# A change to a kernel

A Trainium2 kernel in Tile. Each change is traced through the code before it is run; then its result is given, and at the end why.

## The inputs

From the reference program:

~~~python
D_MODEL = 1024
BATCH = 1
SEQ = 256
DEPTH = 2
N_MIXERS = 2
ATTN_HEADS = 16
ATTN_HEAD_DIM = D_MODEL // ATTN_HEADS
ROT_DIM = ATTN_HEAD_DIM // 4
ROPE_THETA = 500000.0
MOBA_BLOCK = 256
MOBA_TOPK = 3
Q_CHUNK = 64
MLSTM_HEADS = 8
MLSTM_QK_DIM = D_MODEL // (2 * MLSTM_HEADS)
MLSTM_V_DIM = D_MODEL // MLSTM_HEADS
MLSTM_CHUNK = 64
GATE_SOFTCAP = 15.0
MLSTM_IN_WIDTH = 2 * MLSTM_HEADS * MLSTM_QK_DIM + MLSTM_HEADS * MLSTM_V_DIM + D_MODEL + 2 * MLSTM_HEADS
D_FF = ((8 * D_MODEL + 3 * 256 - 1) // (3 * 256)) * 256
RMS_EPS = 1e-6
kernel_name = "hybrid_moba_mlstm_swiglu"
_drawn_inputs = setup_inputs
def setup_inputs(seed: int = 0) -> dict:
    key = jax.random.key(seed)
    ks = jax.random.split(key, 16)
    n_attn = (DEPTH + 1) // 2
    n_mlstm = DEPTH // 2
    out_scale = (2 * DEPTH) ** -0.5
    def dense(k, shape, fan_in, scale=1.0):
        return jax.random.normal(k, shape, jnp.float32) * (scale * fan_in ** -0.5)
    def gain(k, shape):
        return 1.0 + 0.02 * jax.random.normal(k, shape, jnp.float32)
    x = jax.random.normal(ks[0], (BATCH, SEQ, D_MODEL), jnp.float32)
    attn_norm = gain(ks[1], (n_attn, D_MODEL))
    attn_w_qkv = dense(ks[2], (n_attn, D_MODEL, 3 * D_MODEL), D_MODEL)
    attn_w_o = dense(ks[3], (n_attn, D_MODEL, D_MODEL), D_MODEL, out_scale)
    mlstm_norm = gain(ks[4], (n_mlstm, D_MODEL))
    mlstm_w_in = dense(ks[5], (n_mlstm, D_MODEL, MLSTM_IN_WIDTH), D_MODEL)
    i_bias = 0.1 * jax.random.normal(ks[6], (n_mlstm, MLSTM_HEADS), jnp.float32)
    f_bias = (jnp.linspace(3.0, 6.0, MLSTM_HEADS, dtype=jnp.float32)[None, :]
              + 0.1 * jax.random.normal(ks[7], (n_mlstm, MLSTM_HEADS), jnp.float32))
    mlstm_b_gates = jnp.concatenate([i_bias, f_bias], axis=-1)
    mlstm_head_norm = gain(ks[8], (n_mlstm, D_MODEL))
    mlstm_w_out = dense(ks[9], (n_mlstm, D_MODEL, D_MODEL), D_MODEL, out_scale)
    ffn_norm = gain(ks[10], (DEPTH, D_MODEL))
    ffn_w_gate_up = dense(ks[11], (DEPTH, D_MODEL, 2 * D_FF), D_MODEL)
    ffn_w_down = dense(ks[12], (DEPTH, D_FF, D_MODEL), D_FF, out_scale)
    final_norm = gain(ks[13], (D_MODEL,))
    return {"x": x, "attn_norm": attn_norm, "attn_w_qkv": attn_w_qkv, "attn_w_o": attn_w_o,
            "mlstm_norm": mlstm_norm, "mlstm_w_in": mlstm_w_in, "mlstm_b_gates": mlstm_b_gates,
            "mlstm_head_norm": mlstm_head_norm, "mlstm_w_out": mlstm_w_out,
            "ffn_norm": ffn_norm, "ffn_w_gate_up": ffn_w_gate_up, "ffn_w_down": ffn_w_down,
            "final_norm": final_norm}
def setup_inputs(seed=0):
    import zlib
    import numpy as np
    out = dict(_drawn_inputs(seed))
    spreads = {}
    factors = {'attn_norm': 8.0,
     'mlstm_norm': 4.339,
     'mlstm_head_norm': 8.0,
     'ffn_norm': 4.773,
     'final_norm': 2.739}
    for name, (base, spread) in spreads.items():
        noise = np.random.default_rng([zlib.crc32(name.encode()), seed]).standard_normal(out[name].shape)
        drawn = base * np.exp(spread * noise) if base else spread * noise
        out[name] = __import__('jax').numpy.asarray(drawn.astype(out[name].dtype))
    for name, factor in factors.items():
        out[name] = (out[name] * factor).astype(out[name].dtype)
    return out
~~~

## The kernel

This version passes the check below. Parts that the changes do not touch are left out, as marked.

~~~python
from contextlib import ExitStack
import concourse.bass as bass
import concourse.tile as tile
from concourse import mybir
from concourse._compat import with_exitstack
F32 = mybir.dt.float32
F32R = mybir.dt.float32r
BF16 = mybir.dt.bfloat16
AF = mybir.ActivationFunctionType
ALU = mybir.AluOpType
PSUM = bass.MemoryType.PSUM
P = 128
S = 256
NF = 8
# ... lines 15 to 23 stand in the diff
def unit_names():
# ... lines 25 to 31 stand in the diff
        for j in range(4, NJ):
            while nd <= j - LAG and j >= 6:
                n.append((f"d{l}", nd // 2, nd % 2))
# ... lines 35 to 43 stand in the diff
    nc = tc.nc
    names = unit_names()
    index = {n: i for i, n in enumerate(names)}
    const = ctx.enter_context(tc.tile_pool(name="const", bufs=1))
    raw_pool = ctx.enter_context(tc.tile_pool(name="raw", bufs=RAW))
    w_pool = ctx.enter_context(tc.tile_pool(name="wsplit", bufs=8))
    xp = ctx.enter_context(tc.tile_pool(name="xp", bufs=1))
    sm = ctx.enter_context(tc.tile_pool(name="small", bufs=2))
    ps_pool = ctx.enter_context(tc.tile_pool(name="ps", bufs=4, space=PSUM))
    acc_pool = ctx.enter_context(tc.tile_pool(name="acc", bufs=4, space=PSUM))
    ctx.enter_context(tc.manual_schedule(engines={mybir.EngineType.PE}))
# ... lines 55 to 61 stand in the diff
    for _ in range(WARM):
        nc.tensor.matmul(wps[:, 0:S], lhsT=warm[:, 0:P], rhs=warm, start=True, stop=True)
    dummy = const.tile([P, 1], F32, name="dummy")
# ... lines 65 to 101 stand in the diff
        prefetch(c + 1 + look)
        return split[c]
    tcos = tab_t[:, C_COS:C_COS + S]
    tsin = tab_t[:, C_SIN:C_SIN + S]
    amask = tab_t[:, C_AMASK:C_AMASK + S]
    ident = tab_t[:, C_ID:C_ID + P]
    meancol = const.tile([P, 1], F32, name="meancol")
# ... lines 109 to 111 left out
    def mm(o, lhsT, rhs, start, stop):
        nc.tensor.matmul(o, lhsT=lhsT, rhs=rhs, start=start, stop=stop, skip_group_check=True)
    def mm3(o, a, b, start, stop):
        mm(o, a[0], b[0], start, False)
        mm(o, a[0], b[1], False, False)
        mm(o, a[1], b[0], False, stop)
    class Norm:
        def __init__(self, col):
            self.col = col
# ... lines 121 to 126 stand in the diff
            nc.vector.scalar_tensor_tensor(out=self.l[:, f], in0=X[:, f], scalar=wc,
                                           in1=self.h[:, f].bitcast(F32), op0=ALU.mult, op1=ALU.subtract)
        def square(self, f):
            if self.ssum is None:
                self.ssum = sm.tile([P, S], F32, name="ssum", tag="ssum", bufs=1)
                nc.gpsimd.tensor_mul(self.ssum, X[:, f], X[:, f])
            else:
                sq = sm.tile([P, S], F32, name="sq", tag="sq")
                nc.gpsimd.tensor_mul(sq, X[:, f], X[:, f])
                nc.gpsimd.tensor_add(self.ssum, self.ssum, sq)
        def mean(self):
            ms = acc_tile()
            for t in range(2):
                mm(ms[:, t:t + 1], self.ssum[:, t * P:(t + 1) * P], meancol, True, True)
            self.r = sm.tile([P, 2], F32, name="r", tag="r")
            nc.vector.tensor_scalar(self.r, ms[:, 0:2], EPS, None, op0=ALU.add)
            nc.gpsimd.tensor_tensor(out=self.r, in0=self.r, in1=mhalf, op=ALU.pow)
        def rows(self):
            pb = acc_tile()
            for t in range(2):
                nc.tensor.transpose(pb[:, t * P:(t + 1) * P], self.r[:, t:t + 1].to_broadcast([P, P]), ident)
            self.R = sm.tile([P, S], F32, name="R", tag="R")
            nc.scalar.copy(self.R, pb[:, 0:S])
        def R2(self):
            return self.R.unsqueeze(1).to_broadcast([P, 2, S])
        def x(self, f):
# ... lines 153 to 212 stand in the diff
    fin = {}
    def final_part(b):
        xs = X[:, 2 * b:2 * b + 2].rearrange("p f t -> p (f t)")
        if b in (0, 3):
            fin[b] = sm.tile([P, 512], F32, name="fss", tag=f"fss{b}", bufs=1)
            nc.scalar.activation(fin[b], xs, AF.Square)
        else:
            sq = sm.tile([P, 512], F32, name="fsq", tag="fsq", bufs=1)
# ... lines 221 to 224 left out
        ms = ps_tile()
# ... lines 226 to 233 left out
        pb = ps_tile()
        for t in range(2):
            nc.tensor.transpose(pb[:, t * P:(t + 1) * P], r[:, t:t + 1].to_broadcast([P, P]), ident)
        for f in range(NF):
            nc.vector.scalar_tensor_tensor(out=X[:, f], in0=X[:, f], scalar=vt[:, V_FINAL + f:V_FINAL + f + 1],
                                           in1=pb[:, 0:S], op0=ALU.mult, op1=ALU.mult)
            if f % 2:
# ... lines 241 to 254 stand in the diff
        nc.vector.tensor_sub(u[:, 512:1024], mv, u[:, 0:512].bitcast(F32))
        st = pool.tile([P, 2, 768], F32R, name="stk", tag="stk", bufs=bufs)
        for hh in range(2):
            r = slice(hh * 64, hh * 64 + 64)
            nc.sync.dma_start(out=st[0:64, hh].bitcast(F32), in_=u[r, 0:768].bitcast(F32))
            nc.sync.dma_start(out=st[64:128, hh, 0:512].bitcast(F32), in_=u[r, 512:1024].bitcast(F32))
            nc.sync.dma_start(out=st[64:128, hh, 512:768].bitcast(F32), in_=u[r, 0:256].bitcast(F32))
        return st
    def dots(o, T, a0, na, m0, nm):
        a = T[:, 256 + a0:256 + a0 + na]
        mm(o, a, T[:, m0:m0 + nm], True, False)
        mm(o, a, T[:, 512 + m0:512 + m0 + nm], False, True)
    with ExitStack() as actx:
        ap = actx.enter_context(tc.tile_pool(name="attn", bufs=3))
        ap1 = actx.enter_context(tc.tile_pool(name="attn1", bufs=1))
# ... lines 270 to 273 left out
        VT = ap1.tile([P, 2, 16, P], F32R, name="VT")
        swap = [8 + i if i < 8 else i - 8 if i < 16 else i for i in range(32)]
        st = {}
        def rotary(hp, bank):
            b3 = bank.rearrange("p (g t) -> p g t", g=2)
            qk = ap.tile([P, 512], F32, name="qk", tag="qk", bufs=2)
# ... lines 280 to 286 left out
        def v_evict(n0, banks):
            for t in range(2):
                src = banks[t].rearrange("p (h two d) -> p h two d", two=2, d=64)
                dst = VT[:, t, n0 * 8:n0 * 8 + 8].rearrange("p (h two) d -> p h two d", two=2)
                for o in range(2):
                    hs, ls = slice(o * 64, o * 64 + 64), slice(64 - o * 64, 128 - o * 64)
                    nc.scalar.activation(dst[:, :, o, hs], src[:, :, o], AF.Copy, scale=n.r[:, t:t + 1])
                    nc.vector.scalar_tensor_tensor(out=dst[:, :, o, ls], in0=src[:, :, o], scalar=n.r[:, t:t + 1],
# ... lines 295 to 342 stand in the diff
                nc.scalar.copy(o[r, :], po[q, hh * S:(hh + 1) * S])
                nc.vector.tensor_add(o[r, :], po[r, hh * S:(hh + 1) * S], o[r, :])
            oh = ap.tile([P, S], F32R, name="oh", tag="oh", bufs=2)
            ol = ap.tile([P, S], F32R, name="ol", tag="ol", bufs=2)
# ... lines 347 to 404 stand in the diff
            t = fp.tile([P, 512], F32, name="tgu", tag="tgu", bufs=2)
            nc.vector.tensor_mul(t.rearrange("p (g t) -> p g t", g=2), bank.rearrange("p (g t) -> p g t", g=2),
                                 n.R2())
            s = fp.tile([P, S], F32, name="sil", tag="sil", bufs=2)
            nc.scalar.activation(s, t[:, 0:S], AF.Silu)
            hd = fp.tile([P, S], F32, name="hd", tag="hd", bufs=2)
            nc.vector.tensor_mul(hd, s, t[:, S:512])
            hh = fp.tile([P, S], F32R, name="hh", tag="hh", bufs=7)
            hl = fp.tile([P, S], F32R, name="hl", tag="hl", bufs=7)
            nc.scalar.copy(hh, hd)
            nc.vector.tensor_sub(hl, hd, hh.bitcast(F32))
            hid[j] = (hh, hl)
        banks = first_block(f"gu{l}", n)
        for j in range(4):
            post(j, banks[j])
        acc = []
        def down(j):
            if not acc:
                acc.extend(acc_tile() for _ in range(4))
            out_tiles(acc, unit(f"d{l}", j // 2, j % 2), hid.pop(j), j == 0, False)
        nd = 0
        for j in range(4, NJ):
# ... lines 427 to 439 stand in the diff
        mp = mctx.enter_context(tc.tile_pool(name="ml", bufs=2))
        m1 = mctx.enter_context(tc.tile_pool(name="ml1", bufs=1))
        gw = m1.tile([P, NF, 16], F32, name="gw")
        nc.scalar.dma_start(out=gw, in_=wg)
        gwh = m1.tile([P, NF, 16], F32R, name="gwh")
        gwl = m1.tile([P, NF, 16], F32R, name="gwl")
# ... lines 446 to 458 stand in the diff
        nc.gpsimd.memset(VV[:, :, :, 128:129].bitcast(F32), 1.0)
        nc.gpsimd.memset(VV[:, :, :, 257:258].bitcast(F32), 0.0)
        og = m1.tile([P, 2, 1024], F32, name="og")
        banks = first_block("mqk", n)
        mst = {}
        for hp in range(4):
            qkt = m1.tile([P, 512], F32, name=f"mqk{hp}")
# ... lines 466 to 473 left out
        def v_evict2(i, banks):
            for t in range(2):
                src = banks[t].rearrange("p (h d) -> p h d", d=P)
                vh = VV[:, t, 4 * i:4 * i + 4, 0:P]
                vl = VV[:, t, 4 * i:4 * i + 4, 129:257]
                nc.scalar.activation(vh, src, AF.Copy, scale=n.r[:, t:t + 1])
                nc.vector.scalar_tensor_tensor(out=vl, in0=src, scalar=n.r[:, t:t + 1], in1=vh.bitcast(F32),
                                               op0=ALU.mult, op1=ALU.subtract)
        G = m1.tile([P, 2, 16], F32, name="G")
        logf = m1.tile([P, 2, 8], F32, name="logf")
# ... lines 484 to 490 stand in the diff
                nc.vector.scalar_tensor_tensor(out=G[:, t], in0=tp[:, t * 16:(t + 1) * 16], scalar=n.r[:, t:t + 1],
                                               in1=vt[:, V_BIAS:V_BIAS + 16], op0=ALU.mult, op1=ALU.add)
            nc.scalar.activation(G, G, AF.Tanh, scale=1.0 / 15.0)
            nc.vector.tensor_scalar(G, G, 15.0, None, op0=ALU.mult)
            gf = G[:, :, 8:16]
            e = m1.tile([P, 2, 8], F32, name="ge")
            nc.vector.scalar_tensor_tensor(out=e, in0=gf, scalar=-1.0, in1=gf, op0=ALU.mult, op1=ALU.max)
# ... lines 498 to 506 left out
            nc.vector.tensor_scalar(p, z2, 2.0 / 17.0, None, op0=ALU.mult)
            for c in (15, 13, 11, 9, 7, 5, 3, 1):
                nc.vector.scalar_tensor_tensor(out=p, in0=p, scalar=2.0 / c, in1=z2 if c > 1 else z, op0=ALU.add,
                                               op1=ALU.mult)
            nc.vector.scalar_tensor_tensor(out=logf, in0=gf, scalar=0.0, in1=p, op0=ALU.min, op1=ALU.subtract)
        zrow = m1.tile([8, S], F32, name="zrow")
        nc.gpsimd.memset(zrow, 0.0)
# ... lines 514 to 525 stand in the diff
            rows = m1.tile([8, 512], F32, name="rows", tag="rows")
            nc.scalar.copy(rows, rp[0:8, :])
            nc.vector.tensor_tensor_scan(mrow, rows[:, 0:S], rows[:, S:512], 0.0, ALU.add, ALU.max)
            for t in range(2):
                sl = slice(t * P, (t + 1) * P)
                nc.vector.tensor_tensor_scan(frow[:, sl], rows[:, sl], zrow[:, sl], 0.0, ALU.add, ALU.add)
            nc.vector.tensor_sub(frow, frow, mrow)
            nc.scalar.copy(AR[0:8, P:384], frow)
            nc.scalar.copy(AR[0:8, 0:P], frow[:, P:S])
# ... lines 535 to 546 stand in the diff
            E = mp.tile([P, 384], F32, name="E", tag="E", bufs=2)
            for i, b in enumerate((1, 0, 2)):
                nc.scalar.activation(E[:, i * P:(i + 1) * P], ep[:, i * P:(i + 1) * P], AF.Exp,
# ... lines 550 to 555 stand in the diff
            dots(sp[:, 0:P], T, P, P, P, P)
            nc.vector.scalar_tensor_tensor(out=E, in0=sp[:, 0:384], scalar=0.125, in1=E, op0=ALU.mult, op1=ALU.mult)
            ph = mp.tile([P, 384], F32R, name="mph", tag="mph", bufs=3)
            pl = mp.tile([P, 384], F32R, name="mpl", tag="mpl", bufs=3)
            nc.scalar.copy(ph, E)
# ... lines 561 to 586 stand in the diff
            ym[h] = y
        yt = {}
        def heads_c(h):
            y = ym.pop(h)
# ... lines 591 to 598 stand in the diff
                                           op1=ALU.subtract)
            yt[h] = (yh, yl)
        def o_evict(i, banks):
            rh = sm.tile([P, 2], F32, name="rh", tag="rh")
            nc.vector.tensor_scalar(rh, n.r, 0.5, None, op0=ALU.mult)
            for t in range(2):
# ... lines 605 to 637 stand in the diff
    import numpy as np
    t = np.zeros((P, C_END), np.float32)
    pos = np.arange(S, dtype=np.float32)
    inv = np.float32(500000.0) ** (-np.arange(0, 16, 2, dtype=np.float32) / np.float32(16))
    ang = pos[:, None] * inv.astype(np.float32)[None, :]
    cos, sin = np.cos(ang).T, np.sin(ang).T
# ... lines 644 to 652 left out
    t[:, C_EMASK:C_EMASK + S] = np.tile(np.where(i <= j, 0.0, -30000.0), (1, 2))
# ... lines 654 to 659 left out
def _chunks(d):
# ... lines 661 to 663 left out
    def pair(a, ca, cb, h):
        u = np.stack([cols(a, ca, ca + P), cols(a, cb, cb + P)], axis=2)
        return u[:, 4 * h:4 * h + 4].reshape(P, 1024)
    def wide(a, c0, i, h):
        k = (i % 2) * 4 + h * 2
        return cols(a, c0 + (i // 2) * 512, c0 + (i // 2) * 512 + 512)[:, k:k + 2].reshape(P, 1024)
    def rows(a, i, h):
        return a[(2 * i + h) * P:(2 * i + h + 1) * P]
# ... lines 672 to 694 stand in the diff
    return np.stack(out)
def kernel(**inputs):
    import numpy as np
    import concourse.bacc as bacc
    from concourse.bass_utils import run_bass_kernel_spmd
    d = {k: np.asarray(v) for k, v in inputs.items()}
    def col(v):
# ... lines 702 to 723 left out
~~~

## The check

Each version is built for the chip and then run in the instruction-level simulator with its race detector on. The run must end, and the outputs must be finite and agree with the reference within bounds. A version can fail by a data race, a semaphore race, a deadlock, NaN or inf, wrong values, a read of memory that it has not written, or a refusal by the build. The simulator fills memory that was never written with NaN and refuses most reads of bytes that still belong to an earlier tile. Tile gives a tile its slot at its first write; tiles of one tag take their slots in the order in which the code first writes them, while other ready work may be reordered; a deadlock over slots is found when the kernel is built.

## Change 1, to the kernel above

~~~diff
--- before.py
+++ after.py
@@ -15,9 +15,9 @@
 NJ = 22
 EPS = 1e-6
 LOOK = 4
-RAW = 6
+RAW = 4
 LAG = 5
-WARM = 40
+WARM = 20
 C_COS, C_SIN, C_AMASK, C_ID = 0, 256, 512, 768
 C_EMASK, C_TRIU, C_TRIS, C_ID2, C_END = 896, 1152, 1280, 1408, 1416
 V_ATTN, V_FFN0, V_MLSTM, V_FFN1, V_FINAL, V_HEAD, V_BIAS, V_END = 0, 8, 16, 24, 32, 40, 48, 64
@@ -25,7 +25,7 @@
     def each(name, ids):
         return [(name, i, h) for i in ids for h in range(2)]
     def outer(name):
-        return [(name, i, h) for h in range(2) for i in range(4)]
+        return [(name + "*", k, 0) for k in range(NF)]
     def ffn(l):
         n = outer(f"gu{l}")
         nd = 0
@@ -35,9 +35,10 @@
                 nd += 1
             n += each(f"gu{l}", [j])
         return n + [(f"d{l}", i // 2, i % 2) for i in range(nd, NJ)]
-    n = each("aqk", range(4)) + each("av", range(2)) + each("aqk", range(4, 8)) + each("av", range(2, 4))
+    n = outer("aqk") + each("av", (0, 1)) + each("aqk", (4, 5, 6)) + each("av", (2, 3)) + each("aqk", (7,))
     n += each("ao", range(4)) + ffn(0)
-    n += outer("mqk") + each("mv", range(4)) + each("mo", range(4)) + each("mout", range(4)) + ffn(1)
+    n += outer("mqk") + each("mv", (0, 1)) + each("mo", (0, 1)) + each("mv", (2, 3)) + each("mo", (2, 3))
+    n += each("mout", range(4)) + ffn(1)
     return n
 @with_exitstack
 def trunk_kernel(ctx: ExitStack, tc: tile.TileContext, x, w, wg, vec, tab, out):
@@ -55,7 +56,7 @@
     def ps_tile():
         return ps_pool.tile([P, 512], F32, name="ps", tag="ps")
     def acc_tile():
-        return acc_pool.tile([P, 512], F32, name="acc", tag="acc")
+        import traceback; t_ = acc_pool.tile([P, 512], F32, name="acc", tag="acc"); print("ACC", t_.name, [(f.name, f.lineno) for f in traceback.extract_stack()[-4:-1]]); return t_
     warm = const.tile([P, S], BF16, name="warm")
     nc.gpsimd.memset(warm, 0.0)
     wps = acc_tile()
@@ -65,37 +66,33 @@
     nc.scalar.activation(dummy, warm[:, 0:1], AF.Exp)
     X = xp.tile([P, NF, S], F32, name="X")
     vt = const.tile([P, V_END], F32, name="vt")
-    tab_t = const.tile([P, C_EMASK], F32, name="tab_t")
+    tab_t = const.tile([P, C_END], F32, name="tab_t")
     raws = []
     split = {}
-    pieces = {0: 4, 1: 2}
     def load(upto):
         while len(raws) < min(upto, len(names)):
             c = len(raws)
             raw = raw_pool.tile([P, 1024], F32, name="raw", tag="raw")
-            step = 1024 // min(pieces.get(c, 1), 2)
-            for o in range(0, 1024, step):
-                nc.sync.dma_start(out=raw[:, o:o + step], in_=w[c][:, o:o + step])
-                if c < 2:
-                    f = (2 * c + o // step) * 2
-                    nc.sync.dma_start(out=X[:, f:f + 2], in_=x[:, f:f + 2])
+            o = 0
+            if c == 0:
+                nc.sync.dma_start(out=raw[:, 0:S], in_=w[c][:, 0:S])
+                o = S
+            if c < NF:
+                nc.sync.dma_start(out=X[:, c], in_=x[:, c])
+            nc.sync.dma_start(out=raw[:, o:], in_=w[c][:, o:])
+            if c == 3:
+                nc.sync.dma_start(out=tab_t, in_=tab)
             raws.append(raw)
     def prefetch(upto):
         for c in range(len(split), min(upto, len(names))):
-            load(c + RAW)
+            load(c + RAW - 1)
             wh = w_pool.tile([P, 1024], F32R, name="wh", tag="wh")
             wl = w_pool.tile([P, 1024], F32R, name="wl", tag="wl")
-            step = 1024 // pieces.get(c, 1)
-            for o in range(0, 1024, step):
-                sl = slice(o, o + step)
+            for sl in (slice(0, S), slice(S, 1024)) if c == 0 else (slice(0, 1024),):
                 nc.scalar.copy(wh[:, sl], raws[c][:, sl])
                 nc.vector.tensor_sub(wl[:, sl], raws[c][:, sl], wh[:, sl].bitcast(F32))
-                if c < 2:
-                    k = 2 * (c * 2 + o // 512)
-                    if o % 512 == 0:
-                        n0.feed(k)
-                    if (o + step) % 512 == 0:
-                        n0.feed(k + 1)
+                if c < NF and sl.start == 0:
+                    n0.feed(c)
             split[c] = (wh, wl)
     def unit(name, i, h, look=LOOK):
         c = index[(name, i, h)]
@@ -121,6 +118,7 @@
             self.h = xp.tile([P, NF, S], F32R, name="xh", tag="xh")
             self.l = xp.tile([P, NF, S], F32R, name="xl", tag="xl")
             self.ssum = None
+            self.order = ExitStack()
         def feed(self, f):
             wc = vt[:, self.col + f:self.col + f + 1]
             nc.scalar.activation(self.h[:, f], X[:, f], AF.Copy, scale=wc)
@@ -153,60 +151,88 @@
             return (self.h[:, f], self.l[:, f])
         def xt(self, f, t):
             return (self.h[:, f, t * P:(t + 1) * P], self.l[:, f, t * P:(t + 1) * P])
-    def pair_block(name, ids, banks, n, wk, look=LOOK):
-        us = {}
-        for k in wk:
-            for i, b in zip(ids, banks):
-                if (i, k // 4) not in us:
-                    us[i, k // 4] = unit(name, i, k // 4, look)
-                u = us[i, k // 4]
+    def pair_block(name, i, n, bank):
+        for k in range(NF):
+            if k % 4 == 0:
+                u = unit(name, i, k // 4)
+            for g in range(2):
+                o = (k % 4) * S + g * P
+                mm3(bank[:, g * S:(g + 1) * S], (u[0][:, o:o + P], u[1][:, o:o + P]), n.x(k),
+                    k == 0 and g == 0, k == NF - 1)
+            yield
+    def first_block(name, n):
+        banks = [ps_tile() for _ in range(4)]
+        for k in range(NF):
+            u = unit(name + "*", k, 0)
+            for i in range(4):
                 for g in range(2):
-                    o = (k % 4) * S + g * P
-                    mm3(b[:, g * S:(g + 1) * S], (u[0][:, o:o + P], u[1][:, o:o + P]), n.x(k),
+                    o = i * S + g * P
+                    mm3(banks[i][:, g * S:(g + 1) * S], (u[0][:, o:o + P], u[1][:, o:o + P]), n.x(k),
                         k == 0 and g == 0, k == NF - 1)
-    def first_block(name, n, nb=4, outer=True):
-        banks = [ps_tile() for _ in range(nb)]
-        if outer:
-            pair_block(name, range(nb), banks, n, range(7))
-            n.mean()
-            pair_block(name, range(nb), banks, n, range(7, 8))
-        else:
-            for i in range(nb):
-                pair_block(name, [i], [banks[i]], n, range(8))
-                if i == 1:
-                    n.mean()
-        n.rows()
+            if k == 0:
+                n.order.close()
+            if k == 5:
+                n.mean()
+            if k == 6:
+                n.rows()
         return banks
-    def tok_block(name, i0, n):
+    def tok_block(name, i0, n, evict):
         banks = [acc_tile() for _ in range(2)]
-        for hf in range(2):
-            for k in range(4):
-                if k % 2 == 0:
-                    u = unit(name, i0 + hf, k // 2)
-                for t in range(2):
-                    wh, wl = (a[:, (k % 2) * 512:(k % 2 + 1) * 512] for a in u)
-                    mm3(banks[t], n.xt(hf * 4 + k, t), (wh, wl), hf == 0 and k == 0, hf == 1 and k == 3)
-            yield banks
+        for k in range(NF):
+            if k % 2 == 0:
+                u = unit(name, i0 + k // 4, k // 2 % 2)
+            for t in range(2):
+                wh, wl = (a[:, (k % 2) * 512:(k % 2 + 1) * 512] for a in u)
+                mm3(banks[t], n.xt(k, t), (wh, wl), k == 0, k == NF - 1)
+                yield
+        evict(i0 // 2, banks)
+    class Stream:
+        def __init__(self, *gens):
+            self.gens = list(gens)
+        def fill(self, steps):
+            while steps > 0 and self.gens:
+                ready, gen = self.gens[0]
+                if not ready():
+                    return
+                if next(gen, self) is self:
+                    self.gens.pop(0)
+                else:
+                    steps -= 1
+    def always():
+        return True
     def out_tiles(acc, u, rhs, first, last, fs=range(NF)):
         for f in fs:
             o = f * P
             mm3(acc[f // 2][:, (f % 2) * S:(f % 2 + 1) * S], (u[0][:, o:o + P], u[1][:, o:o + P]), rhs,
                 first and f % 2 == 0, last)
+    def out_steps(acc, name, i, src):
+        for b in range(4):
+            if b == 0:
+                if i == 0:
+                    acc.extend(acc_tile() for _ in range(4))
+                u, rhs = unit(name, i // 2, i % 2), src.pop(i)
+            out_tiles(acc, u, rhs, i == 0, False, fs=(2 * b, 2 * b + 1))
+            yield
     def residual(acc, b):
         xs = X[:, 2 * b:2 * b + 2].rearrange("p f t -> p (f t)")
         nc.vector.tensor_add(xs, xs, acc[b])
     def finish(acc, steps, col):
         n = Norm(col) if col is not None else None
+        if n is not None:
+            n.order.enter_context(
+                tc.manual_schedule(engines={mybir.EngineType.DVE, mybir.EngineType.Activation}))
         for b in range(4):
             for i, (u, rhs) in enumerate(steps):
                 out_tiles(acc, u, rhs, False, i == len(steps) - 1, fs=(2 * b, 2 * b + 1))
             residual(acc, b)
             if n is None:
                 final_part(b)
-            else:
-                n.feed(2 * b)
-                n.feed(2 * b + 1)
+            elif b > 0:
+                n.feed(2 * b - 2)
+                n.feed(2 * b - 1)
         if n is not None:
+            n.feed(6)
+            n.feed(7)
             for f in range(NF):
                 n.square(f)
         return n
@@ -241,14 +267,10 @@
                 nc.sync.dma_start(out=out[:, f - 1:f + 1], in_=X[:, f - 1:f + 1])
     n = n0 = Norm(V_ATTN)
     nc.sync.dma_start(out=vt, in_=vec)
-    load(2)
-    nc.sync.dma_start(out=tab_t, in_=tab[:, 0:C_EMASK])
-    prefetch(2)
+    prefetch(NF - 1)
     for f in range(NF):
         n.square(f)
-    banks = first_block("aqk", n, outer=False)
-    tab2 = const.tile([P, C_END - C_EMASK], F32, name="tab2")
-    nc.scalar.dma_start(out=tab2, in_=tab[:, C_EMASK:C_END])
+    banks = first_block("aqk", n)
     def stacks(pool, mv, bufs, ubufs=2):
         u = pool.tile([P, 1024], F32R, name="u", tag="u", bufs=ubufs)
         nc.scalar.copy(u[:, 0:512], mv)
@@ -295,48 +317,49 @@
                                                    in1=dst[:, :, o, hs].bitcast(F32), op0=ALU.mult,
                                                    op1=ALU.subtract)
         pr = {}
-        def scores(hp):
-            T = st.pop(hp)
-            for hh in range(2):
-                sc = ps_tile()
-                dots(sc[:, 0:P], T[:, hh], 0, P, 0, P)
-                dots(sc[:, P:384], T[:, hh], P, P, 0, S)
-                mx = sm.tile([P, 2], F32, name="mx", tag="mx")
-                ss = sm.tile([P, 2], F32, name="ss", tag="ss")
-                pt = ap.tile([P, 384], F32, name="p", tag="p", bufs=4)
-                for t, sl, ms in ((0, slice(0, P), slice(P, S)), (1, slice(P, 384), slice(0, S))):
-                    nc.vector.tensor_tensor_reduce(out=pt[:, sl], in0=sc[:, sl], in1=amask[:, ms], scale=-0.125,
-                                                   scalar=3.0e38, op0=ALU.add, op1=ALU.min,
-                                                   accum_out=mx[:, t:t + 1])
-                    nc.scalar.activation(pt[:, sl], pt[:, sl], AF.Exp, bias=mx[:, t:t + 1], scale=-1.0,
-                                         accum_out=ss[:, t:t + 1])
-                nc.vector.reciprocal(ss, ss)
-                for t, sl in ((0, slice(0, P)), (1, slice(P, 384))):
-                    nc.gpsimd.tensor_scalar(pt[:, sl], pt[:, sl], ss[:, t:t + 1], None, op0=ALU.mult)
-                pr[2 * hp + hh] = pt
+        def scores(h):
+            T = st[h // 2][:, h % 2]
+            sc = ps_tile()
+            dots(sc[:, 0:P], T, 0, P, 0, P)
+            dots(sc[:, P:384], T, P, P, 0, S)
+            mx = sm.tile([P, 2], F32, name="mx", tag="mx", bufs=3)
+            ss = sm.tile([P, 2], F32, name="ss", tag="ss", bufs=3)
+            pt = ap.tile([P, 384], F32, name="p", tag="p", bufs=4)
+            for t, sl, ms in ((0, slice(0, P), slice(P, S)), (1, slice(P, 384), slice(0, S))):
+                nc.vector.tensor_tensor_reduce(out=pt[:, sl], in0=sc[:, sl], in1=amask[:, ms], scale=-0.125,
+                                               scalar=3.0e38, op0=ALU.add, op1=ALU.min, accum_out=mx[:, t:t + 1])
+                nc.scalar.activation(pt[:, sl], pt[:, sl], AF.Exp, bias=mx[:, t:t + 1], scale=-1.0,
+                                     accum_out=ss[:, t:t + 1])
+            nc.vector.reciprocal(ss, ss)
+            for t, sl in ((0, slice(0, P)), (1, slice(P, 384))):
+                nc.gpsimd.tensor_scalar(pt[:, sl], pt[:, sl], ss[:, t:t + 1], None, op0=ALU.mult)
+            pr[h] = pt
         pT = {}
-        def transposes(hp):
-            for h in (2 * hp, 2 * hp + 1):
-                pt = pr.pop(h)
-                tp = ps_tile()
-                for i in range(3):
-                    nc.tensor.transpose(tp[:, i * P:(i + 1) * P], pt[:, i * P:(i + 1) * P], ident)
-                ph = ap.tile([P, 384], F32R, name="ph", tag="ph", bufs=3)
-                pl = ap.tile([P, 384], F32R, name="pl", tag="pl", bufs=3)
-                nc.scalar.copy(ph, tp[:, 0:384])
-                nc.vector.tensor_sub(pl, tp[:, 0:384], ph.bitcast(F32))
-                pT[h] = (ph, pl)
+        def transposes(h):
+            pt = pr.pop(h)
+            tp = ps_tile()
+            for i in range(3):
+                nc.tensor.transpose(tp[:, i * P:(i + 1) * P], pt[:, i * P:(i + 1) * P], ident)
+            ph = ap.tile([P, 384], F32R, name="ph", tag="ph", bufs=3)
+            pl = ap.tile([P, 384], F32R, name="pl", tag="pl", bufs=3)
+            nc.scalar.copy(ph, tp[:, 0:384])
+            nc.vector.tensor_sub(pl, tp[:, 0:384], ph.bitcast(F32))
+            pT[h] = (ph, pl)
         ot = {}
-        def values(hp):
-            po = ps_tile()
-            for hh in range(2):
-                h = 2 * hp + hh
-                c = hh * S
-                a = pT.pop(h)
-                mm(po[:, c:c + S], VT[:, 0, h], a[0][:, 0:S], True, False)
-                mm(po[:, c:c + S], VT[:, 0, h], a[1][:, 0:S], False, False)
-                mm(po[:, c + P:c + S], VT[:, 1, h], a[0][:, S:384], False, False)
-                mm(po[:, c + P:c + S], VT[:, 1, h], a[1][:, S:384], False, True)
+        pair = {}
+        def values(h):
+            hp, hh = h // 2, h % 2
+            if hh == 0:
+                pair[hp] = ps_tile()
+            po = pair[hp]
+            c = hh * S
+            a = pT.pop(h)
+            mm(po[:, c:c + S], VT[:, 0, h], a[0][:, 0:S], True, False)
+            mm(po[:, c:c + S], VT[:, 0, h], a[1][:, 0:S], False, False)
+            mm(po[:, c + P:c + S], VT[:, 1, h], a[0][:, S:384], False, False)
+            mm(po[:, c + P:c + S], VT[:, 1, h], a[1][:, S:384], False, True)
+            if hh == 0:
+                return
             o = ap.tile([P, S], F32, name="o", tag="o", bufs=2)
             for hh in range(2):
                 r, q = slice(hh * 64, hh * 64 + 64), slice(64 - hh * 64, 128 - hh * 64)
@@ -347,58 +370,24 @@
             nc.scalar.copy(oh, o)
             nc.vector.tensor_sub(ol, o, oh.bitcast(F32))
             ot[hp] = (oh, ol)
-        acc = []
-        def wo(hp):
-            if not acc:
-                acc.extend(acc_tile() for _ in range(4))
-            out_tiles(acc, unit("ao", hp // 2, hp % 2), ot.pop(hp), hp == 0, False)
         def qk(hp):
             b = ps_tile()
-            pair_block("aqk", [hp], [b], n, range(8))
+            yield from pair_block("aqk", hp, n, b)
             rotary(hp, b)
         for hp in range(4):
             rotary(hp, banks[hp])
-        for b in tok_block("av", 0, n):
-            pass
-        v_evict(0, b)
-        qk(4)
-        scores(0)
-        qk(5)
-        scores(1)
-        transposes(0)
-        qk(6)
-        scores(2)
-        transposes(1)
-        values(0)
-        qk(7)
-        scores(3)
-        transposes(2)
-        values(1)
-        for i, b in enumerate(tok_block("av", 2, n)):
-            if i == 0:
-                scores(4)
-                transposes(3)
-                values(2)
-        v_evict(1, b)
-        wo(0)
-        scores(5)
-        transposes(4)
-        values(3)
-        wo(1)
-        scores(6)
-        transposes(5)
-        values(4)
-        wo(2)
-        scores(7)
-        transposes(6)
-        values(5)
-        wo(3)
-        transposes(7)
-        values(6)
-        wo(4)
-        values(7)
-        wo(5)
-        n = finish(acc, [(unit("ao", 3, i), ot.pop(6 + i)) for i in range(2)], V_FFN0)
+        acc = []
+        main = Stream((always, tok_block("av", 0, n, v_evict)), *[(always, qk(hp)) for hp in (4, 5, 6)],
+                      (always, tok_block("av", 2, n, v_evict)), (always, qk(7)),
+                      *[((lambda hp=hp: hp in ot), out_steps(acc, "ao", hp, ot)) for hp in range(7)])
+        main.fill(14)
+        for i in range(16 + 5):
+            for f, h, q in ((scores, i, 1), (transposes, i - 2, 1), (values, i - 5, 2)):
+                if 0 <= h < 16:
+                    f(h)
+                main.fill(q)
+        main.fill(99)
+        n = finish(acc, [(unit("ao", 3, 1), ot.pop(7))], V_FFN0)
     def ffn(l, n, fp, col):
         hid = {}
         def post(j, bank):
@@ -427,13 +416,15 @@
             while nd <= j - LAG and j >= 6:
                 down(nd)
                 nd += 1
-            b = ps_tile() if j > 5 else acc_tile()
-            pair_block(f"gu{l}", [j], [b], n, range(8))
+            b = ps_tile() if j > 4 else acc_tile()
+            for _ in pair_block(f"gu{l}", j, n, b):
+                pass
             post(j, b)
-        while nd < NJ - 2:
+        last = (NJ - 1,) if col is not None else (NJ - 2, NJ - 1)
+        while nd < last[0]:
             down(nd)
             nd += 1
-        return finish(acc, [(unit(f"d{l}", j // 2, j % 2), hid.pop(j)) for j in (NJ - 2, NJ - 1)], col)
+        return finish(acc, [(unit(f"d{l}", j // 2, j % 2), hid.pop(j)) for j in last], col)
     with tc.tile_pool(name="ffn0", bufs=2) as fp:
         n = ffn(0, n, fp, V_MLSTM)
     with ExitStack() as mctx:
@@ -446,13 +437,13 @@
         nc.scalar.copy(gwh, gw)
         nc.vector.tensor_sub(gwl, gw, gwh.bitcast(F32))
         emask = m1.tile([P, S], BF16, name="emask")
-        nc.gpsimd.tensor_copy(emask, tab2[:, 0:S])
+        nc.gpsimd.tensor_copy(emask, tab_t[:, C_EMASK:C_EMASK + S])
         idb = m1.tile([P, P], BF16, name="idb")
         nc.gpsimd.tensor_copy(idb, ident)
-        triu = tab2[:, C_TRIU - C_EMASK:C_TRIU - C_EMASK + P]
-        tris = tab2[:, C_TRIS - C_EMASK:C_TRIS - C_EMASK + P]
+        triu = tab_t[:, C_TRIU:C_TRIU + P]
+        tris = tab_t[:, C_TRIS:C_TRIS + P]
         sel = m1.tile([P, 8], F32R, name="sel")
-        nc.gpsimd.tensor_copy(sel, tab2[:, C_ID2 - C_EMASK:C_ID2 - C_EMASK + 8])
+        nc.gpsimd.tensor_copy(sel, tab_t[:, C_ID2:C_ID2 + 8])
         AR = m1.tile([P, 384], F32R, name="AR")
         nc.gpsimd.memset(AR.bitcast(F32), 0.0)
         VV = m1.tile([P, 2, 8, 258], F32R, name="VV")
@@ -484,7 +475,7 @@
         bias = m1.tile([P, 3, 8], F32, name="bias")
         em = m1.tile([P, 2, 8], F32, name="em")
         def gates_1():
-            tp = acc_tile()
+            tp = ps_tile()
             for t in range(2):
                 nc.tensor.transpose(tp[:, t * 16:(t + 1) * 16], graw[:, t * P:(t + 1) * P], ident[0:16, 0:16])
             for t in range(2):
@@ -514,12 +505,12 @@
         mrow = m1.tile([8, S], F32, name="mrow")
         frow = m1.tile([8, S], F32, name="frow")
         def gates_2():
-            fp = acc_tile()
+            fp = ps_tile()
             mm(fp[:, 0:16], triu, logf.rearrange("p a b -> p (a b)"), True, True)
             mm(fp[:, 16:24], tris, logf[:, 0], True, True)
             nc.vector.tensor_sub(bias[:, 0:2], G[:, :, 0:8], fp[:, 0:16].rearrange("p (a b) -> p a b", a=2))
             nc.vector.tensor_add(bias[:, 2], G[:, 0, 0:8], fp[:, 16:24])
-            rp = acc_tile()
+            rp = ps_tile()
             for t in range(2):
                 nc.tensor.transpose(rp[0:8, t * P:(t + 1) * P], logf[:, t], ident)
                 nc.tensor.transpose(rp[0:8, S + t * P:S + (t + 1) * P], G[:, t, 0:8], ident)
@@ -535,12 +526,12 @@
             nc.vector.tensor_sub(AR[32:40, P:384], frow, AR[0:8, P:384].bitcast(F32))
             nc.vector.tensor_sub(AR[32:40, 0:P], frow[:, P:S], AR[0:8, 0:P].bitcast(F32))
         def gates_3():
-            mp_ = acc_tile()
+            mp_ = ps_tile()
             for t in range(2):
                 nc.tensor.transpose(mp_[:, t * 8:(t + 1) * 8], mrow[:, t * P:(t + 1) * P], ident[0:8, 0:8])
             nc.scalar.activation(em.rearrange("p a b -> p (a b)"), mp_[:, 0:16], AF.Exp, scale=-2.0)
         pmat = {}
-        def heads_a(h):
+        def heads_e(h):
             ep = ps_tile()
             mm(ep[:, 0:384], sel[:, h:h + 1].to_broadcast([P, P]), AR, True, False)
             mm(ep[:, 0:S], idb, emask, False, True)
@@ -550,6 +541,9 @@
                                      bias=bias[:, b, h:h + 1])
             if h % 2 == 0:
                 mst["now"] = stacks(mp, mst[h // 2], 2, 1)
+            pmat[h] = E
+        def heads_a(h):
+            E = pmat[h]
             T = mst["now"][:, h % 2]
             sp = ps_tile()
             dots(sp[:, P:384], T, 0, P, 0, S)
@@ -561,26 +555,30 @@
             nc.vector.tensor_sub(pl, E, ph.bitcast(F32))
             pmat[h] = (ph, pl)
         ym = {}
-        def heads_b(h):
-            ph, pl = pmat.pop(h)
-            hp_ = mp.tile([P, 2, 129], F32, name="hpre", tag="hpre", bufs=2)
+        hpre = {}
+        def heads_b(h, t):
+            if t == 0:
+                hpre[h] = (mp.tile([P, 2, 129], F32, name="hpre", tag="hpre", bufs=2),
+                           sm.tile([P, 8], F32, name="hsc", tag="hsc", bufs=3))
+            ph, pl = pmat[h]
+            hp_, sc = hpre[h]
             sq = mp.tile([P, P], F32, name="hsq", tag="hsq", bufs=1)
-            sc = sm.tile([P, 8], F32, name="hsc", tag="hsc", bufs=3)
             ssq, d2, rs = sc[:, 0:2], sc[:, 2:4], sc[:, 4:6]
-            for t, blocks in ((0, ((P, 0),)), (1, ((S, 0), (0, 1)))):
-                nb = ps_tile()
-                for i, (o, s) in enumerate(blocks):
-                    mm(nb[:, 0:258], ph[:, o:o + P], VV[:, s, h], i == 0, False)
-                    mm(nb[:, 0:258], pl[:, o:o + P], VV[:, s, h], False, i == len(blocks) - 1)
-                nc.scalar.copy(hp_[:, t], nb[:, 128:257])
-                nc.vector.tensor_add(hp_[:, t, 1:129], nb[:, 0:P], hp_[:, t, 1:129])
-                nc.scalar.activation(sq, hp_[:, t, 1:129], AF.Square, scale=128.0 ** -0.5,
-                                     accum_out=ssq[:, t:t + 1])
+            blocks = ((P, 0),) if t == 0 else ((S, 0), (0, 1))
+            nb = ps_tile()
+            for i, (o, s) in enumerate(blocks):
+                mm(nb[:, 0:258], ph[:, o:o + P], VV[:, s, h], i == 0, False)
+                mm(nb[:, 0:258], pl[:, o:o + P], VV[:, s, h], False, i == len(blocks) - 1)
+            nc.scalar.copy(hp_[:, t], nb[:, 128:257])
+            nc.vector.tensor_add(hp_[:, t, 1:129], nb[:, 0:P], hp_[:, t, 1:129])
+            nc.scalar.activation(sq, hp_[:, t, 1:129], AF.Square, scale=128.0 ** -0.5, accum_out=ssq[:, t:t + 1])
+            if t == 0:
+                return
             nc.vector.tensor_mul(d2, hp_[:, :, 0], hp_[:, :, 0])
             nc.vector.tensor_tensor(out=d2, in0=d2, in1=em[:, :, h], op=ALU.max)
             nc.vector.scalar_tensor_tensor(out=rs, in0=d2, scalar=EPS, in1=ssq, op0=ALU.mult, op1=ALU.add)
             nc.gpsimd.tensor_tensor(out=rs, in0=rs, in1=mhalf, op=ALU.pow)
-            y = mp.tile([P, 2, P], F32, name="y", tag="y", bufs=2)
+            y = mp.tile([P, 2, P], F32, name="y", tag="y", bufs=3)
             for t in range(2):
                 nc.vector.scalar_tensor_tensor(out=y[:, t], in0=hp_[:, t, 1:129], scalar=rs[:, t:t + 1],
                                                in1=og[:, t, h * P:(h + 1) * P], op0=ALU.mult, op1=ALU.mult)
@@ -591,8 +589,8 @@
             tp = ps_tile()
             for t in range(2):
                 nc.tensor.transpose(tp[:, t * P:(t + 1) * P], y[:, t], ident)
-            yh = mp.tile([P, S], F32R, name="yh", tag="yh", bufs=2)
-            yl = mp.tile([P, S], F32R, name="yl", tag="yl", bufs=2)
+            yh = mp.tile([P, S], F32R, name="yh", tag="yh", bufs=3)
+            yl = mp.tile([P, S], F32R, name="yl", tag="yl", bufs=3)
             hn = vt[:, V_HEAD + h:V_HEAD + h + 1]
             nc.scalar.activation(yh, tp[:, 0:S], AF.Copy, scale=hn)
             nc.vector.scalar_tensor_tensor(out=yl, in0=tp[:, 0:S], scalar=hn, in1=yh.bitcast(F32), op0=ALU.mult,
@@ -605,33 +603,25 @@
                 o = og[:, t, i * 512:(i + 1) * 512]
                 nc.scalar.activation(o, banks[t], AF.Tanh, scale=rh[:, t:t + 1])
                 nc.vector.tensor_scalar(o, o, 0.5, 0.5, op0=ALU.mult, op1=ALU.add)
-        def seq(gen, *fs):
-            for b, f in zip(gen, fs):
-                if f:
-                    f()
-            return b
-        v_evict2(0, seq(tok_block("mv", 0, n), gates_1, None))
-        v_evict2(1, seq(tok_block("mv", 2, n), gates_2, None))
+        acc = []
+        main = Stream((always, tok_block("mv", 0, n, v_evict2)), (always, tok_block("mo", 0, n, o_evict)),
+                      (always, tok_block("mv", 2, n, v_evict2)), (always, tok_block("mo", 2, n, o_evict)),
+                      *[((lambda h=h: h in yt), out_steps(acc, "mout", h, yt)) for h in range(7)])
+        main.fill(8)
+        gates_1()
+        main.fill(10)
+        gates_2()
+        main.fill(6)
         gates_3()
-        heads_a(0)
-        o_evict(0, seq(tok_block("mo", 0, n), lambda: heads_a(1), None))
-        heads_b(0)
-        o_evict(1, seq(tok_block("mo", 2, n), lambda: heads_a(2), lambda: heads_b(1)))
-        acc = [acc_tile() for _ in range(4)]
-        def wout(h):
-            out_tiles(acc, unit("mout", h // 2, h % 2), yt.pop(h), h == 0, False)
-        heads_a(3)
-        heads_c(0)
-        for h in range(8):
-            if h + 4 < 8:
-                heads_a(h + 4)
-            if h + 2 < 8:
-                heads_b(h + 2)
-            if h + 1 < 8:
-                heads_c(h + 1)
-            if h < 6:
-                wout(h)
-        n = finish(acc, [(unit("mout", 3, i), yt.pop(6 + i)) for i in range(2)], V_FFN1)
+        main.fill(2)
+        for i in range(8 + 3):
+            for f, h, q in ((heads_c, i - 3, 1), (heads_e, i, 2), (lambda h: heads_b(h, 0), i - 2, 1),
+                            (heads_a, i, 2), (lambda h: heads_b(h, 1), i - 2, 1)):
+                if 0 <= h < 8:
+                    f(h)
+                main.fill(q)
+        main.fill(99)
+        n = finish(acc, [(unit("mout", 3, 1), yt.pop(7))], V_FFN1)
     with tc.tile_pool(name="ffn1", bufs=2) as fp:
         ffn(1, n, fp, None)
 def _tables():
@@ -672,23 +662,27 @@
     wq, wo = d["attn_w_qkv"][0], d["attn_w_o"][0]
     wi, wu = d["mlstm_w_in"][0], d["mlstm_w_out"][0]
     out = []
+    pairs = {"aqk": (wq, 1024, 0), "mqk": (wi, 0, 512)}
+    for l in range(2):
+        pairs[f"gu{l}"] = (d["ffn_w_gate_up"][l], 0, 2816)
     for n, i, h in unit_names():
-        if n == "aqk":
-            c = pair(wq, 1024 + i * P, i * P, h)
+        if n.endswith("*"):
+            a, ca, cb = pairs[n[:-1]]
+            c = np.stack([a[i * P:(i + 1) * P, c0:c0 + 512].reshape(P, 4, P) for c0 in (ca, cb)], axis=2)
+            c = c.reshape(P, 1024)
+        elif n in pairs:
+            a, ca, cb = pairs[n]
+            c = pair(a, ca + i * P, cb + i * P, h)
         elif n == "av":
             c = wide(wq, 2048, i, h)
         elif n == "ao":
             c = rows(wo, i, h)
-        elif n == "mqk":
-            c = pair(wi, i * P, 512 + i * P, h)
         elif n == "mv":
             c = wide(wi, 1024, i, h)
         elif n == "mo":
             c = wide(wi, 2048, i, h)
         elif n == "mout":
             c = rows(wu, i, h)
-        elif n.startswith("gu"):
-            c = pair(d["ffn_w_gate_up"][int(n[2])], i * P, 2816 + i * P, h)
         else:
             c = rows(d["ffn_w_down"][int(n[1])], i, h)
         out.append(c)
~~~

### Trace

1. The diff, hunk by hunk.
 - Constants: `RAW` 6 to 4, `WARM` 40 to 20.
 - `unit_names`: `outer` gives `(name+"*", k, 0)` for k = 0..7; the av/aqk and mv/mo orders change.
 - `acc_tile` gains a print.
 - `tab_t` becomes `C_END` wide and `tab2` goes; `load`/`prefetch` reorder the DMAs of `raw`, `X` and `tab`, and the feeds.
 - `Norm.order`, `pair_block`, `first_block`, `tok_block`, `Stream`, `out_steps` and `finish`: generators, tags ps and acc, and a manual order for two engines.
 - Attention: per-head `scores`, `transposes`, `values`, and a `Stream` that fills the gaps.
 - ffn: j = 5 takes a ps bank, and `last` may hold one unit.
 - mLSTM: gates move to ps, `heads_e` is split off, `heads_b(h, t)`, tags y/yh/yl get 3 slots, `Stream`.
 - Host packing: the "*" chunks.

2. Print line. It runs while the kernel is built and returns `t_`, still named "acc" under tag "acc". It adds no instruction.

3. Loads. `prefetch(7)` runs c = 0..6 with `load(c + 3)`. At c = 0 raws 0..2 exist; at c = 6 raws 0..8 exist, so `X[:, 7]` is loaded before `n.square(7)` in the code. Raw 4 takes the slot of raw 0 after the copy and subtraction of split 0, which need no PE work. `feed(7)` comes at `unit("aqk*", 3, 0)`, which calls `prefetch(8)`, ahead of `n.x(7)` at k = 7. `vt` is loaded before the first feed, and `tab_t` at c == 3 is traced before `n.rows()` reads `ident`. These close.

4. Packing of "*" units. Is the column right? The stack has shape (P, 4, 2, P), so pair i and side g start at i*256 + g*128. `first_block` reads `o = i * S + g * P`, the same number. Row block `i*P` in the chunk is contraction block k. The pair (1024, 0) for aqk and (0, 512) for mqk match the old calls. Closed.

5. Unit order. Names give aqk*, av 0-1, aqk 4-6, av 2-3, aqk 7, ao. `main` lists the same sequence. A unit c call splits up to c+4, which reuses the slot of c-4; its readers come earlier in the code. The mLSTM list agrees too.

6. Attention schedule up to the output projection. Steps: 14 first, then 4 per trip. av 0 ends at 16, qk 4..6 at 24, 32, 40, av 2 at 56, qk 7 at 64. `scores(8)` at i = 8 needs `st[4]`, made once 24 steps are done, and at the start of i = 8 there are 46. `scores(14)` at i = 14 needs `st[7]`; step 64 is reached in trip 12, whose last fill pops qk 7 and runs `rotary(7)`. `values(8)` at i = 13 needs the second `v_evict`, run at step 57 in trip 10. Closed.

7. Tag ph has 3 slots while `transposes(i-2)` precedes `values(i-5)`. Does the fourth live tile lock? The copy into ph(i-2) waits for PE's reads of ph(i-5). PE only has to get past one fill and `values(i-5)`. The ps slots then hold at most tp(i-2), the qk bank, po, and sc(i), and the last frees through DVE alone. Slots come from a free pool, so PE reaches `values` and the copy follows. No cycle.

8. Output stream. `fill` tests before every step: `ready, gen = self.gens[0]` and `if not ready(): return`. The test for an output generator is `lambda hp=hp: hp in ot`. Does it stay true over the four steps? In `out_steps` the first step executes `u, rhs = unit(name, i // 2, i % 2), src.pop(i)`, and `src` is `ot`. After that first `yield`, key 0 is gone from `ot`.

9. Trip 12 by hand. `values(7)` has run and `ot` holds 0..3. `main.fill(2)` pops qk 7, finds 0 in `ot`, and runs b = 0: four acc tiles are made, `ot.pop(0)`, and the six products per f for f = 0, 1 go into `acc[0]`. `steps` becomes 1. The loop calls `ready()` again: `0 in ot` is false, so `fill` returns. `gens[0]` is not popped. Every later call, through i = 20 and `main.fill(99)`, meets the same false test and returns.

10. What is lost. Head pair 0 never reaches `acc[1]`, `acc[2]`, `acc[3]`; pairs 1..6 reach none. `finish` then adds only pair 7, `ot.pop(7)`, with `first` False. Thus X receives for features 0..255 two of eight pairs, and for features 256..1023 at most one. This is unconditional; no schedule restores it.

11. Does that lock anything instead? oh has 2 slots, and the accessors of oh(0) are the emitted products of step b = 0 that read it plus the split. oh(1) has no PE reader and is released after `ol` is formed, so oh(2) can take its slot. Splits for ao units that are never used have no PE readers and release freely. `unit("ao", 3, 1)` simply prefetches through the skipped ones. The build can end.

12. The banks of `acc[1..3]`. Their first write is a matmul with `start=False`. The Trainium skill's PSUM page states that such a matmul adds where the written bit is set and overwrites where it is clear. The slots earlier served the warm-up, `mean`, `rows` and four `av` banks; the av groups set the bits over all 512 columns. So old v sums are added into the residual in such banks. These sums are finite. The accumulate may also be taken as a read of another tile's bytes, which would be refused at that moment.

13. mLSTM. The same test, `h in yt`, and the same `yt` pop: 64 token steps end in trip 5, `o_evict` runs, then head 0 makes one step and the stream stops. Heads 1..6 are dropped there too. `og`, `VV`, `em` and `bias` are written ahead of their readers. yh has 3 slots, and unread ones release after their split, so `heads_c` goes on.

14. `finish` opens a manual order for DVE and Activation, closed at k == 0 of the next `first_block`. Within it come residual, feeds and splits in code order, none waiting on later PE work. How it nests with the PE order is not shown. ffn at j = 5 takes a ps bank freed by `post`; `last` for col set is (21,), and `down` covers 0..20. Closed.

15. Ranking. The certain fault is the readiness test that turns false after its own first step, losing most of both output projections. Values stay finite, so a large mismatch is forecast. The rival is a refusal of the stale accumulate in `acc[1..3]`, met earlier if the simulator counts accumulation as a read. Wrong values rank first.

Verdict before the run: it gives wrong values (chance of passing: 3 in 100).

### Result

The version read memory that it had not written, or went out of bounds.

~~~text
RuntimeError: Attempt to read data for psum tensor acc_1350 (id: 45) accessed memory that's potentially conflicting with
  - acc_523 (line 59, id: 9)
~~~

## Trying a fix

Steps 8 to 10 and 12 found this fault. `acc_1350` is likely a residual bank that never got its opening product; `acc_523`, made at line 59, is the older tile in its PSUM bytes. Readiness must be tested only before a generator's first step; `Stream.fill` serves both `ot` and `yt`.

~~~diff
--- before.py
+++ after.py
@@ -195,4 +195,5 @@
                 if not ready():
                     return
+                self.gens[0] = (always, gen)
                 if next(gen, self) is self:
                     self.gens.pop(0)
~~~

Once `ready()` holds, the entry carries `always`, so all four steps run and the next head is tested afresh; every bank opens with a start matmul. In attention, the third `oh` waits on head pair 0, whose steps end in trip 13, ahead of `values(9)` in trip 14. In mLSTM, head 0 ends in trip 5, before the fourth `yh`. Slot use now differs, and a race formerly hidden behind the early stop remains possible, but the counts favour a pass. Chance of passing: 84 in 100.

The patched version passed the check.

The pass confirms that all steps after an output stream's first one now run, with no deadlock and values within bounds. The patch cures the fault: the readiness test still gates each head's start. It gives up no overlap and no part of the change, and the one edit serves both uses of `Stream`. Which instruction made the refused read stays inferred, and the patched version was not run on a chip.

## Why change 1 failed

A readiness test may gate a start, but it must not be asked again once the started work has removed the key that it looks at. Before the change, `wo` and `wout` called `out_tiles` over all eight f at once, so each bank got its `start=True` matmul. By the Trainium skill's PSUM page, a matmul without `first_mm` adds wherever the written bit is set. A chip would add old v sums and lose most of the output projection.

The trace in hindsight. Steps 8 to 10 found the true cause, and step 12 reached the likely event. Step 9 miscounts one detail: `mm3` emits three products per f, so f = 0, 1 give six in all, not six per f. The ranking in step 15 went wrong: "Wrong values rank first", although step 12 had written that the accumulate "may also be taken as a read of another tile's bytes, which would be refused at that moment".

The check's description points to the refusal: it refuses most reads of bytes that still belong to an earlier tile, and an accumulating matmul on set bits reads its destination. That event comes in `finish`, before any output can be compared. Running the four acc slots in turn would have shown that `acc[1]`, `acc[2]` and `acc[3]` all follow av banks, with no fresh `start=True` write.

Step 13 found the same test in the mLSTM, `h in yt`. The failing run stopped before it could show that one, and the patched version lacks both faults. The step counts recount correctly: step 64 of the attention stream is reached in trip 12, and the 64 token steps of the mLSTM end in trip 5.

To carry over. When a readiness test is asked again before each step of a generator, check whether one of its steps removes what the test looks at. If a skipped step held the `start=True` matmul, expect the next accumulating matmul on that recycled bank, where the written bits are still set, to be refused as a stale read before values are compared.
